# A change to a kernel

A Trainium2 kernel in Tile for eight cores. Each change is traced through the code before it is run; then its result is given, and at the end why.

## The inputs

From the reference program:

~~~python
D_MODEL = 1024
BATCH = 1
SEQ = 2048
DEPTH = 1
DEC_BATCH = 1
DEC_SEQ = 256
PAST_LEN = 128
DA_HEADS = 4
DA_HEAD_DIM = 64
DA_V_DIM = 2 * DA_HEAD_DIM
DA_WIDTH = DA_HEADS * DA_V_DIM
RW_WIDTH = D_MODEL - DA_WIDTH
RW_HEAD = 64
RW_HEADS = RW_WIDTH // RW_HEAD
DECAY_LORA = 64
ICLR_LORA = 64
GATE_LORA = 128
D_FF = 4 * D_MODEL
ROPE_THETA = 10000.0
Q_BLOCK = 128
NORM_EPS = 1e-6
LN_X_EPS = 64e-5
DA_QK_COLS = DA_HEADS * 2 * DA_HEAD_DIM
DA_COLS = 2 * DA_QK_COLS + DA_WIDTH
RW_COLS = 3 * RW_WIDTH + DECAY_LORA + ICLR_LORA + GATE_LORA
IN_COLS = DA_COLS + RW_COLS
kernel_name = "hymba_diffattn_birwkv7_encoder"
_first_inputs = setup_float32
_narrow_inputs = setup_float32
~~~

The reference program's inputs, by name, type and shape, before any split over the cores:

~~~text
x_prompt: bfloat16 [1, 2048, 1024]
x_sample: bfloat16 [1, 256, 1024]
norm1_g: bfloat16 [1, 1024]
w_in: bfloat16 [1, 1024, 3328]
q_norm_g: bfloat16 [1, 64]
k_norm_g: bfloat16 [1, 64]
lam_q1: bfloat16 [1, 64]
lam_k1: bfloat16 [1, 64]
lam_q2: bfloat16 [1, 64]
lam_k2: bfloat16 [1, 64]
subln_g: bfloat16 [1, 128]
mu_prev: bfloat16 [1, 1792]
mu_next: bfloat16 [1, 1792]
w0: bfloat16 [1, 2, 512]
w_up: bfloat16 [1, 2, 64, 512]
a0: bfloat16 [1, 2, 512]
a_up: bfloat16 [1, 2, 64, 512]
g_up: bfloat16 [1, 128, 512]
k_k: bfloat16 [1, 512]
k_a: bfloat16 [1, 512]
r_k: bfloat16 [1, 8, 64]
ln_x_g: bfloat16 [1, 512]
ln_x_b: bfloat16 [1, 512]
w_out: bfloat16 [1, 1024, 1024]
norm2_g: bfloat16 [1, 1024]
w_ff1: bfloat16 [1, 1024, 4096]
w_ff2: bfloat16 [1, 4096, 1024]
~~~

## The kernel

This version passes the check below. Parts that the changes do not touch are left out, as marked.

~~~python
import math
from contextlib import ExitStack
import numpy as np
import concourse.bass as bass
from concourse import mybir
from concourse.kernels.custom_comms.mesh import (
    tile_mesh_allgather_device,
    tile_mesh_alltoall_device,
)
F32 = mybir.dt.float32
BF = mybir.dt.bfloat16
FH = mybir.dt.float16
AF = mybir.ActivationFunctionType
OP = mybir.AluOpType
AX = mybir.AxisListType
GROUPS = [list(range(8))]
SHARD = ("core_a", "core_b", "hbm")
CDEC = math.exp(-0.5)
# ... lines 19 to 56 left out
def kernel(tc, ins, outs, dbg=None):
# ... lines 58 to 60 left out
    def dump(name, ap):
        if dbg is not None:
            dbg(nc, name, ap)
# ... lines 64 to 68 left out
    V = nc.vector
    A = nc.scalar
    G = nc.gpsimd
    PE = nc.tensor
    SY = nc.sync
    PEE = mybir.EngineType.PE
    E2 = (slice(0, 64), slice(64, 128))
    base = es.enter_context(tc.tile_pool(name="base", bufs=1))
    psum = es.enter_context(tc.tile_pool(name="psum", bufs=1, space=bass.MemoryType.PSUM))
    def ps(tag, dt=F32, n=512):
        nb = {"s": 3, "pv": 1, "ra": 2, "rb": 2}[tag]
        return psum.tile([128, n], dt, tag=tag, bufs=nb, name="ps_" + tag)
    early = tc.alloc_tile_pool(name="early", bufs=1, side="right")
    am = tc.alloc_tile_pool(name="am", bufs=1)
    mid = tc.alloc_tile_pool(name="mid", bufs=1)
# ... lines 84 to 91 left out
    SY.dma_start(out=xp[:, 0, :], in_=x_pr[bass.ds(p128, 128), :])
    g1b = e0.tile([128, 1024], BF, name="g1b")
    SY.dma_start(out=g1b[:], in_=ins["norm1_g"][0].partition_broadcast(128))
    SY.dma_start(out=xp[:, 1, :], in_=x_pr[bass.ds(p128 + 1024, 128), :])
    SY.dma_start(out=xs[0:32, :], in_=x_sm[bass.ds(p32, 32), :])
    cfh = base.tile([128, 256], FH, name="cfh")
    SY.dma_start(out=cfh[:], in_=cfh_d[:, :])
    for j, (src, off) in enumerate(
        (
            (x_pr, (p128 + 2047) % 2048),
            (x_pr, p128 + 1023),
            (x_sm, (p32 + 255) % 256),
            (x_pr, p128 + 128),
# ... lines 105 to 108 left out
        SY.dma_start(out=xs[32 + j : 33 + j, :], in_=src[bass.ds(off, 1), :])
    perm = cfh[:, 0:128]
    idh = cfh[:, 128:256]
# ... lines 112 to 126 left out
    with nc.allow_non_contiguous_dma("columns"):
        SY.dma_start(out=hmk[:], in_=hm_d[bass.ds(pid, 1), :].partition_broadcast(128))
        for j, nm in ((1, "mu_prev"), (2, "mu_next")):
            src = ins[nm][0]
            SY.dma_start(out=colb[:, j + 4 : j + 7 : 2], in_=src[1536:1792].rearrange("(j c) -> c j", j=2))
        for j, nm in ((1, "mu_prev"), (2, "mu_next")):
            src = ins[nm][0]
# ... lines 134 to 142 left out
        SY.dma_start(out=colb[0:64, 0:1], in_=ins["q_norm_g"][0].unsqueeze(1))
        SY.dma_start(out=colb[64:128, 0:1], in_=ins["k_norm_g"][0].unsqueeze(1))
# ... lines 145 to 157 left out
    SY.dma_start(out=wup[0:64, :, :], in_=ins["w_up"][0][:, :, bass.ds(p64, 64)].rearrange("d r c -> r d c"))
    SY.dma_start(out=wup[64:128, :, :], in_=ins["a_up"][0][:, :, bass.ds(p64, 64)].rearrange("d r c -> r d c"))
    cbf = base.tile([128, 128 + 128 + 64 + 640 + 512], BF, name="cbf")
    SY.dma_start(out=cbf[:], in_=cbf_d[:, :])
    bd1 = cbf[:, 0:128]
    idb = cbf[:, 128:256]
# ... lines 164 to 169 left out
    SY.dma_start(out=rope[:], in_=cs_d[:, :, :])
    gup = base.tile([128, 64], BF, name="gup")
    SY.dma_start(out=gup[:], in_=ins["g_up"][0][:, bass.ds(p64, 64)])
    lnb_ = base.tile([128, 2, 64], BF, name="lnb_")
    SY.dma_start(out=lnb_[:, 0, :], in_=ins["ln_x_g"][0][bass.ds(p64, 64)].partition_broadcast(128))
    SY.dma_start(out=lnb_[:, 1, :], in_=ins["ln_x_b"][0][bass.ds(p64, 64)].partition_broadcast(128))
    lamb = base.tile([128, 4, 64], BF, name="lamb")
    for j, nm in enumerate(("lam_q1", "lam_k1", "lam_q2", "lam_k2")):
        SY.dma_start(out=lamb[:, j, :], in_=ins[nm][0].partition_broadcast(128))
    def cf(j, r=slice(0, 128)):
        return colf[r, j : j + 1]
    A.preload_act_table_set("natural_log_exp_and_others")
    def rs_pow(out, in_, epsj, rows=slice(0, 128), tmp=None):
        tmp = out if tmp is None else tmp
        A.activation(out=tmp, in_=in_, func=AF.Ln, bias=cf(epsj, rows))
        A.activation(out=out, in_=tmp, func=AF.Exp, scale=-0.5)
    def sigm(out, in_):
        A.activation(out=in_, in_=in_, func=AF.Ln, bias=1.0)
        A.activation(out=out, in_=in_, func=AF.Exp, scale=-1.0)
# ... lines 189 to 197 left out
    def norm_tile(ti):
        n = 128 if ti < 2 else 38
        src = xp[:, ti, :] if ti < 2 else xs[:]
        A.activation(out=sqj[:n, :], in_=src, func=AF.Square, scale=1.0 / 32, accum_out=st[:n, ti : ti + 1])
        rs_pow(st[:n, 3 + ti : 4 + ti], st[:n, ti : ti + 1], 21, slice(0, n))
        V.scalar_tensor_tensor(out=hb[:n, ti, :], in0=src, scalar=st[:n, 3 + ti : 4 + ti], in1=g1b[:n, :], op0=OP.mult, op1=OP.mult)
        for q in range(2):
            pt = ps(("ra", "rb")[q], FH, 4 * n)
# ... lines 206 to 208 left out
            pv = pt[:].rearrange("p (k n) -> p k n", k=4)
# ... lines 210 to 222 left out
    V.tensor_copy(out=colf[:, 0:16], in_=colb[:])
    V.tensor_scalar(out=colf[0:64, 0:1], in0=colf[0:64, 0:1], scalar1=0.125, scalar2=None, op0=OP.mult)
    for j in range(4):
        V.tensor_tensor(out=colf[:, 16 + j : 17 + j], in0=colf[:, 1 + 2 * j : 2 + 2 * j], in1=colf[:, 2 + 2 * j : 3 + 2 * j], op=OP.add)
    V.tensor_scalar(out=colf[:, 16:20], in0=colf[:, 16:20], scalar1=-1.0, scalar2=1.0, op0=OP.mult, op1=OP.add)
    V.tensor_scalar(out=colf[:, 9:11], in0=colf[:, 9:11], scalar1=-1.0, scalar2=None, op0=OP.mult)
    V.tensor_scalar(out=colf[:, 20:21], in0=colf[:, 12:13], scalar1=-1.0, scalar2=1.0, op0=OP.mult, op1=OP.add)
# ... lines 230 to 233 left out
    for j in range(2):
        pt = ps("s")
        for hm_, c0, n in ((hmA, 0, 128), (hmB, 128, 160), (hmC, 288, 6)):
            for k in range(8):
                PE.matmul(pt[:, c0 : c0 + n], w_l[:, k, j * 128 : j * 128 + 128], hm_[:, k, :], start=(k == 0), stop=(k == 7))
        A.copy(out=zl[:, j, 1:261].rearrange("p (t f) -> p t f", t=2)[:, :, 0:128], in_=pt[:, 0:256].rearrange("p (t f) -> p t f", t=2))
        A.copy(out=zl[:, j, 261:293], in_=pt[:, 256:288])
        V.tensor_tensor(out=zl[:, j, 0:261:130], in0=pt[:, 288:291], in1=hmk[:, 0:3], op=OP.mult)
        V.tensor_tensor(out=zl[:, j, 129:260:130], in0=pt[:, 291:293], in1=hmk[:, 3:5], op=OP.mult)
        V.tensor_tensor(out=zl[:, j, 293:294], in0=pt[:, 293:294], in1=hmk[:, 5:6], op=OP.mult)
        m_ = ml[:, j, :]
        jj = 2 + j
        V.tensor_scalar(out=m_, in0=zl[:, j, 1:293], scalar1=cf(16 + jj), scalar2=None, op0=OP.mult)
        V.scalar_tensor_tensor(out=m_, in0=zl[:, j, 0:292], scalar=cf(1 + 2 * jj), in1=m_, op0=OP.mult, op1=OP.add)
        V.scalar_tensor_tensor(out=m_, in0=zl[:, j, 2:294], scalar=cf(2 + 2 * jj), in1=m_, op0=OP.mult, op1=OP.add)
        le = e0.tile([128, 292], F32, tag="le", name="le")
        if j == 0:
            A.activation(out=le[0:64, :], in_=ml[0:64, 0, :], func=AF.Exp, scale=2.0)
            sigm(le[0:64, :], le[0:64, :])
            V.tensor_scalar(out=ml[0:64, 0, :], in0=le[0:64, :], scalar1=-2.0, scalar2=1.0, op0=OP.mult, op1=OP.add)
        else:
            A.activation(out=le[:], in_=m_, func=AF.Exp, scale=-1.0)
            sigm(m_, le[:])
    tile_mesh_allgather_device(tc, lg[:], ml[:], "R p j f -> S p R j f", replica_groups=GROUPS)
# ... lines 258 to 279 stand in the diff
    zal = mid.tile([128, 36, 64], BF, name="zal")
    oa = [base.tile([128, 8, 128], BF, name="oa%d" % t) for t in range(2)]
    orw = base.tile([128, 8, 2, 64], BF, name="orw")
    osm = base.tile([32, 8, 192], BF, name="osm")
    osw = base.tile([128, 2, 64], BF, name="osw")
    lamt = base.tile([128, 2, 64], F32, name="lamt")
    G.tensor_tensor(out=lamt[:, 0, :], in0=lamb[:, 0, :], in1=lamb[:, 1, :], op=OP.mult)
    G.tensor_tensor(out=lamt[:, 1, :], in0=lamb[:, 2, :], in1=lamb[:, 3, :], op=OP.mult)
    lams = base.tile([128, 4], F32, name="lams")
    V.tensor_reduce(out=lams[:, 0:2], in_=lamt[:], axis=AX.X, op=OP.add)
    A.activation(out=lams[:, 0:2], in_=lams[:, 0:2], func=AF.Exp)
    V.tensor_tensor(out=lams[:, 2:3], in0=lams[:, 1:2], in1=lams[:, 0:1], op=OP.subtract)
    V.tensor_scalar(out=lams[:, 2:3], in0=lams[:, 2:3], scalar1=0.2, scalar2=None, op0=OP.subtract)
    neglam = lams[:, 2:3]
    e0.release()
    tr = tc.alloc_tile_pool(name="tr", bufs=1)
# ... lines 296 to 303 left out
    def seg_l(i, rows):
        if i < 2:
            return lg[rows, 4 * i : 4 * i + 4, 0, 0:128]
        if i < 4:
            return lg[rows, 4 * i - 8 : 4 * i - 4, 0, 130:258]
        return lg[rows, :, 0, 260:292]
    def proj(wt, i, n, m, tag="s"):
        pt = ps(tag)
        for k in range(8):
            PE.matmul(as_seg(pt[:m, :n], i), wt[:, k, :], seg_rhs(i, k), start=(k == 0), stop=(k == 7))
        return pt
    def zoff(i):
        return 2 + SEGS[i][0] + (2 if i == 4 else 0)
    def inproj(i):
        s0, n = SEGS[i]
        for j, (nm, wt, m) in enumerate((("rk", w_rk, 128), ("v", w_vv, 64))):
            pt = proj(wt, i, n, m)
            A.copy(out=Z[nm][:, zoff(i) : zoff(i) + n], in_=pt[:m, :n])
    def qkproj(i):
        s0, n = SEGS[i]
        pq = proj(w_qk, i, n, 128)
        sq = tr.tile([128, 512], BF, tag="sqk", name="sqk")
# ... lines 326 to 332 stand in the diff
        pr = ps("s")
        PE.matmul(pr[:, :n], perm, xn[:, :n], start=True, stop=True)
        r0 = s0 if i < 4 else 0
        t1 = tr.tile([128, 512], FH, tag="kk", name="kk")
        t2 = tr.tile([128, 512], FH, tag="ak", name="ak")
        V.tensor_tensor(out=t1[:, :n], in0=pr[:, :n], in1=rope[:, 1, r0 : r0 + n], op=OP.mult)
        G.tensor_tensor(out=t2[:, :n], in0=xn[:, :n], in1=rope[:, 0, r0 : r0 + n], op=OP.mult)
        V.tensor_tensor(out=t1[:, :n], in0=t1[:, :n], in1=t2[:, :n], op=OP.add)
        SY.dma_start(out=qaug[0:64, s0 : s0 + n], in_=t1[0:64, :n])
        SY.dma_start(out=kaug[0:64, s0 : s0 + n], in_=t1[64:128, :n])
    def vproj(i):
        b0 = SEGS[i][0] // 128
        nb = SEGS[i][1] // 128
        pt = ps("s")
        for b in range(nb):
            for k in range(8):
                if i < 2:
                    lh = hTA[:, b0 + b, k, :]
                elif i < 4:
                    lh = hTB[:, b0 + b - 8, k, 0:128]
                else:
                    lh = hTs[:, k, b * 128 : b * 128 + 128]
                PE.matmul(pt[:, b * 128 : b * 128 + 128], lh, w_vd[:, k, :], start=(k == 0), stop=(k == 7))
        A.copy(out=vda[:, b0 : b0 + nb, 0:128], in_=pt[:, : nb * 128].rearrange("p (b c) -> p b c", c=128))
    def mix(eng, nm, i, out, j, rows):
        z = Z[nm]
# ... lines 359 to 364 stand in the diff
    def tt(nm, dt=FH, n=512, bufs=None):
        return tr.tile([128, n], dt, tag=nm, name=nm, bufs=bufs)
    def elem(i):
        s0, n = SEGS[i]
        nch = n // 64
        c0 = s0 // 64
        N = slice(0, n)
        mrk = tt("mrk")
        mix(V, "rk", i, mrk[:, N], 0, 128)
        r2 = tt("r2")
        k2 = tt("k2")
        for h in range(2):
            SY.dma_start(out=k2[E2[h], N], in_=mrk[64:128, N])
# ... lines 378 to 384 stand in the diff
        A.activation(out=sg[:, N], in_=pw[:, N], func=AF.Exp, bias=cf(9), scale=-1.0)
        pa = ps("s")
        PE.matmul(as_seg(pa[:, N], i) if i < 4 else pa[:, N].rearrange("p (r f) -> p r f", r=8), wup[64:128, :, :].rearrange("p d c -> p (d c)"), seg_l(i, E2[1]), start=True, stop=True)
        a_ = tt("a_")
        ae = tt("yr", F32)
        A.activation(out=ae[:, N], in_=pa[:, N], func=AF.Exp, bias=cf(10), scale=-1.0)
        sigm(sg[:, N], sg[:, N])
        sigm(a_[:, N], ae[:, N])
        lc = tt("lc", F32)
        V.tensor_tensor_scan(out=lc[:, N], data0=rst[:, N], data1=sg[:, N], initial=0.0, op0=OP.mult, op1=OP.add)
        lo, hi = (0, 32) if i < 4 else (32, 36)
        A.activation(out=gS[0:64, c0 : c0 + nch], in_=lc[0:64, 63:n:64], func=AF.Exp, scale=-CDEC)
# ... lines 397 to 417 stand in the diff
        V.tensor_scalar(out=ak[:, N], in0=a_[:, N], scalar1=cf(12), scalar2=cf(20), op0=OP.mult, op1=OP.add)
        V.tensor_tensor(out=ak[:, N], in0=ak[:, N], in1=k2[:, N], op=OP.mult)
        V.tensor_tensor(out=a_[:, N], in0=a_[:, N], in1=kk[:, N], op=OP.mult)
        pb = tt("pb", BF)
        G.tensor_tensor(out=pb[:, N], in0=r2[:, N], in1=ak[:, N], op=OP.mult)
        ra = tr.tile([128, 2, 512], BF, tag="RA", name="RA", bufs=3)
        bt = tt("Bt", BF, bufs=3)
        kt = tt("Kt", BF, bufs=3)
        V.tensor_tensor(out=ra[:, 1, N], in0=kk[:, N], in1=ea[:, N], op=OP.mult)
        V.tensor_tensor(out=bt[:, N], in0=a_[:, N], in1=ek[:, N], op=OP.mult)
        V.tensor_tensor(out=kt[:, N], in0=ak[:, N], in1=ek[:, N], op=OP.mult)
        V.tensor_tensor(out=ra[:, 0, N], in0=r2[:, N], in1=er[:, N], op=OP.mult)
        nb = n // 128
        b0 = s0 // 128
        pv_ = ps("s", FH, 1024)
        for b in range(nb):
            PE.transpose(pv_[:, b * 64 : b * 64 + 64], mv[:, b * 128 : b * 128 + 128], idh[:64, :64])
        A.copy(out=vt[:, b0 : b0 + nb, :], in_=pv_[:, : nb * 64].rearrange("p (b c) -> p b c", c=64))
        pbn = ps("s")
        for b in range(nb):
            PE.matmul(pbn[:, b : b + 1], pb[:, b * 128 : b * 128 + 128], colb[:, 13:14], start=True, stop=True)
        V.tensor_copy(out=bon[:, b0 : b0 + nb], in_=pbn[:, :nb])
        return ra, bt, kt
# ... lines 441 to 453 stand in the diff
            t_ = g["n"]
            g["RH"] = tr.tile([128, 2, 2, 128], BF, tag="RH%d" % t_, name="RH")
            g["TK"] = tr.tile([128, 2, 2, 2, 64], BF, tag="TK%d" % t_, name="TK")
            g["S"] = tr.tile([128, 2, 2, 192], BF, tag="S%d" % t_, name="Sb")
            g["X"] = tr.tile([128, 2, 2, 192], BF, tag="X%d" % t_, name="Xb")
            G.tensor_copy(out=g["X"][:, :, :, 128:192], in_=i64.unsqueeze(1).unsqueeze(1).broadcast_to([128, 2, 2, 64]))
            for bi in range(2):
                lb = g["gi"] * 2 + bi
                tok = slice(lb * 128, lb * 128 + 128)
                for d in range(2):
                    sc = ps(("ra", "rb")[d])
                    dr = E2[d]
                    for e in range(2):
                        ch = slice(lb * 128 + e * 64, lb * 128 + e * 64 + 64)
                        er = E2[e]
                        PE.matmul(sc[er, :].rearrange("p (a b) -> p a b", a=2)[:, :, 0:64], bt[dr, ch], ra[dr, :, ch], start=True, stop=True)
                        PE.matmul(sc[er, 64:192].rearrange("p (a b) -> p a b", a=2), kt[dr, ch], ra[dr, :, ch], start=True, stop=True)
                        PE.matmul(sc[er, 192:256], ra[dr, 1, ch], bt[dr, ch], start=True, stop=True)
                    V.tensor_tensor(out=g["X"][:, bi, d, 0:128], in0=sc[:, 192:320], in1=mask[d][:, 192:320], op=OP.mult)
                    V.tensor_tensor(out=g["S"][:, bi, d, :], in0=sc[:, 0:192], in1=mask[d][:, 0:192], op=OP.mult)
                pt = ps("ra", BF, 1024)
                PE.transpose(pt[:, 0:128], ra[:, 1, tok], idb)
                PE.transpose(pt[:, 128:256], bt[:, tok], idb)
                PE.transpose(pt[:, 256:384], kt[:, tok], idb)
                A.activation(out=g["RH"][:, bi, :, 0:64], in_=pt[:, 0:128].rearrange("p (d j) -> p d j", d=2), func=AF.Copy, scale=-1.0)
                evac(g["TK"][:, bi, :, :, :].rearrange("p a d j -> p (a d j)"), pt[:, 128:384])
            cur = {}
            for bi in range(2):
                for d in range(2):
                    for e in range(2):
                        x = g["X"][E2[e], bi, d, :]
                        cur[bi, d, e] = (x[:, 0:64], x[:, 64:128], x[:, 128:192], x[:, 64:192])
            g["cur"] = cur
        def makv(g):
            bk = [ps("ra"), ps("rb")]
            for bi in range(2):
                for d in range(2):
                    for e in range(2):
                        er = E2[e]
                        PE.matmul(bk[e][er, (bi * 2 + d) * 64 : (bi * 2 + d) * 64 + 64], g["S"][er, bi, d, 128:192], vt[er, g["gb"] + bi, :], start=True, stop=True)
            for e in range(2):
                er = E2[e]
                evac(g["RH"][er, :, :, 64:128], bk[e][er, 0:256].rearrange("p (b d c) -> p b d c", b=2, d=2))
        def level(g, lv):
            wd = (192, 192, 192, 192, 128, 64)[lv]
            cur = g["cur"]
            bk = [ps("ra"), ps("rb")]
            nx = [tr.tile([128, 2, 192], BF, tag="L%d%d%d" % (g["n"], lv % 2, p), name="Lv") for p in range(2)]
            with tc.manual_schedule(engines={PEE}):
                for bi in range(2):
                    for u in range(2):
                        for p in range(2):
                            d, e = (u, p) if lv % 2 == 0 else (p, u)
                            X, XT, TT_, XTT = cur[bi, d, e]
                            qr = E2[u]
                            pr = E2[p]
                            o = bk[p][qr, bi * wd : (bi + 1) * wd]
                            if lv == 5:
                                PE.matmul(o, X, TT_, start=True, stop=False)
                                PE.matmul(o, i64[pr, :], TT_, start=False, stop=True)
                            elif lv == 4:
                                PE.matmul(o[:, 0:64], XT, X, start=True, stop=True)
                                PE.matmul(o[:, 64:128], X, TT_, start=True, stop=False)
                                PE.matmul(o[:, 64:128], i64[pr, :], TT_, start=False, stop=True)
                            else:
                                PE.matmul(o[:, 0:64], XT, X, start=True, stop=True)
                                PE.matmul(o[:, 64:192], X, XTT, start=True, stop=True)
                                PE.matmul(o[:, 128:192], i64[pr, :], TT_, start=False, stop=True, skip_group_check=True)
                            t_ = nx[p][qr, bi, :]
                            if lv == 5:
                                cur[bi, d, e] = t_[:, 0:64]
                            elif lv == 4:
                                cur[bi, d, e] = (t_[:, 0:64], None, t_[:, 64:128], None)
                            else:
                                cur[bi, d, e] = (t_[:, 0:64], t_[:, 64:128], t_[:, 128:192], t_[:, 64:192])
            for p in range(2):
                evac(nx[p][:, :, 0:wd], bk[p][:, 0 : 2 * wd].rearrange("p (b c) -> p b c", b=2))
        def tx(g):
            bk = [ps("ra"), ps("rb")]
            for bi in range(2):
                for d in range(2):
                    for e in range(2):
                        er = E2[e]
                        PE.matmul(bk[e][er, (bi * 2 + d) * 128 : (bi * 2 + d) * 128 + 128], g["cur"][bi, d, e], g["RH"][er, bi, d, :], start=True, stop=True)
            g["WU"] = tr.tile([128, 2, 2, 128], BF, tag="WU%d" % g["n"], name="WU")
            for e in range(2):
                er = E2[e]
                evac(g["WU"][er, :, :, :], bk[e][er, 0:512].rearrange("p (b d c) -> p b d c", b=2, d=2))
        def pqy(g):
            bk = [ps("ra"), ps("rb")]
            S, wu, TK, gb, i, gi, ra = g["S"], g["WU"], g["TK"], g["gb"], g["i"], g["gi"], g["ra"]
            with tc.manual_schedule(engines={PEE}):
                for bi in range(2):
                    blk = gb + bi
                    for d in range(2):
                        dr = E2[d]
                        sl = bi if d == 0 else 1 - bi
                        for e in range(2):
                            er = E2[e]
# ... lines 553 to 557 left out
                            PE.matmul(oP, i64[er, :], i64[er, :], start=False, stop=True)
                            PE.matmul(oQ, TK[er, bi, 1, d, :], vt[er, blk, :], start=True, stop=False)
                            PE.matmul(oQ, TK[er, bi, 0, d, :], wu[er, bi, d, 64:128], start=False, stop=True)
                    for e in range(2):
                        er = E2[e]
                        o = bk[e][er, 384 + bi * 64 : 448 + bi * 64]
                        for d in range(2):
                            PE.matmul(o, S[er, bi, d, 64:128], vt[er, blk, :], start=(d == 0), stop=False)
                            PE.matmul(o, S[er, bi, d, 0:64], wu[er, bi, d, 64:128], start=False, stop=(d == 1))
            lo, hi = (0, 32) if i < 4 else (32, 36)
            for e in range(2):
                for d in range(2):
                    dr = E2[d]
                    f0 = gb * 2 + e if d == 0 else lo + hi - 1 - ((gb + 1) * 2 + e)
                    dst = pq_[dr, f0 : f0 + 3 : 2, d * 64 : d * 64 + 64 + (128 - 64 * d)]
                    if d == 0:
                        dst = pq_[dr, f0 : f0 + 3 : 2, :].rearrange("p s (q c) -> p s q c", c=64)[:, :, 0:3:2, :]
                    else:
                        dst = pq_[dr, f0 : f0 + 3 : 2, 64:192].rearrange("p s (q c) -> p s q c", c=64)
                    evac(dst, bk[e][dr, 128:384].rearrange("p (q s c) -> p s q c", q=2, s=2))
                rr = ra[:, 0, gi * 256 : gi * 256 + 256].rearrange("p (b f) -> p b f", b=2)[:, :, e * 64 : e * 64 + 64]
                ro = reff[:, gb * 128 : gb * 128 + 256].rearrange("p (b f) -> p b f", b=2)[:, :, e * 64 : e * 64 + 64]
# ... lines 580 to 598 stand in the diff
        for s in range(a, b):
            pz = ps("ra")
            with tc.manual_schedule(engines={PEE}):
                PE.matmul(pz[:, 0:64], idb, pq_[:, s, 128:192], start=True, stop=False)
                PE.matmul(pz[:, 0:64], pq_[:, s, 0:128], zst[:, s, :], start=False, stop=True)
            V.tensor_scalar(out=zst[:, s + 1, :], in0=pz[:, 0:64], scalar1=gS[:, s : s + 1], scalar2=None, op0=OP.mult)
    def align(lo, hi):
        G.tensor_copy(out=zal[0:64, lo:hi, :], in_=zst[0:64, lo:hi, :])
        rev = slice(hi - 1, None if lo == 0 else lo - 1, -1)
        V.tensor_copy(out=zal[64:128, lo:hi, :], in_=zst[64:128, rev, :])
    def post(i):
# ... lines 610 to 612 left out
        pz = ps("rb")
        pg = ps("ra")
# ... lines 615 to 627 left out
        N = slice(0, nb)
        def t3(nm, dt=F32):
            return tr.tile([128, 512], dt, tag=nm, name=nm)[:, 0:256].rearrange("p (b c) -> p b c", c=64)
# ... lines 631 to 635 left out
        V.tensor_tensor(out=y[:, N, :], in0=pz[:, : nb * 64].rearrange("p (b c) -> p b c", c=64), in1=y0[:, bs, :], op=OP.add)
        s_ = tr.tile([128, 16], F32, tag="pst", name="pst")
        V.tensor_reduce(out=s_[:, 0:nb], in_=y[:, N, :], axis=AX.X, op=OP.add)
        V.tensor_scalar(out=s_[:, 0:nb], in0=s_[:, 0:nb], scalar1=1.0 / 64, scalar2=None, op0=OP.mult)
        V.tensor_tensor(out=y[:, N, :], in0=y[:, N, :], in1=bc(s_[:, 0:nb]), op=OP.subtract)
        y2 = t3("lc")
        A.activation(out=y2[:, N, :], in_=y[:, N, :], func=AF.Square, scale=0.125)
        V.tensor_reduce(out=s_[:, 4 : 4 + nb], in_=y2[:, N, :], axis=AX.X, op=OP.add)
        rs_pow(s_[:, 8 : 8 + nb], s_[:, 4 : 4 + nb], 23)
        V.tensor_tensor(out=y[:, N, :], in0=y[:, N, :], in1=bc(s_[:, 8 : 8 + nb]), op=OP.mult)
        V.tensor_tensor(out=y[:, N, :], in0=y[:, N, :], in1=bc2(lnb_[:, 0, :]), op=OP.mult)
        vb = t3("sg")
        G.tensor_tensor(out=vb[:, N, :], in0=vt[:, bs, :], in1=bc(bon[:, bs]), op=OP.mult)
        G.tensor_tensor(out=vb[:, N, :], in0=vb[:, N, :], in1=bc2(lnb_[:, 1, :]), op=OP.add)
        V.tensor_tensor(out=y[:, N, :], in0=y[:, N, :], in1=vb[:, N, :], op=OP.add)
        oo = orw[:, b0 % 8 : b0 % 8 + 4, b0 // 8, :] if i < 4 else osw[:]
        V.tensor_tensor(out=oo, in0=pg[:, : nb * 64].rearrange("p (b c) -> p b c", c=64), in1=y[:, N, :], op=OP.mult)
        if i == 4:
            for b in range(2):
                for s4 in range(4):
                    SY.dma_start(out=osm[:, b * 4 + s4, 128:192], in_=osw[s4 * 32 : s4 * 32 + 32, b, :])
    for i in (0, 1, 2, 3, 4):
        inproj(i)
    G.tensor_copy(out=gss[:].rearrange("p (r f) -> p r f", r=8), in_=lg[:, :, 1, 260:292])
# ... lines 660 to 668 stand in the diff
    early.release()
# ... lines 670 to 685 stand in the diff
        mx = attp.tile([128, 4, 4], F32, tag="mx", name="mx", bufs=2)
        nkc = (nk + 511) // 512
        kc = min(nk, 512)
        for qb in range(nqb):
            for c in range(nkc):
                pt = ps("s")
                PE.matmul(pt[:, :kc], qaug[:, q0 + qb * 128 : q0 + qb * 128 + 128], kaug[:, k0 + c * 512 : k0 + c * 512 + kc], start=True, stop=True)
                V.tensor_reduce(out=mx[:, qb, c : c + 1], in_=pt[:, :kc], axis=AX.X, op=OP.max)
        nm = attp.tile([128, 4], F32, tag="nm", name="nm", bufs=2)
        nmh = attp.tile([128, 4], FH, tag="nmh", name="nmh", bufs=2)
        V.tensor_reduce(out=nm[:, :nqb], in_=mx[:, :nqb, :nkc], axis=AX.X, op=OP.max)
        V.tensor_scalar(out=nmh[:, :nqb], in0=nm[:, :nqb], scalar1=-1.0, scalar2=None, op0=OP.mult)
        pm = ps("pv")
        for qb in range(nqb):
            PE.matmul(pm[64:65, qb * 128 : qb * 128 + 128], nmh[:, qb : qb + 1], idh, start=True, stop=True)
        V.tensor_copy(out=qaug[64:65, q0 : q0 + nq], in_=pm[64:65, :nq])
        nkt = nk // 128
        P = attp.tile([128, 16, 512], BF, tag="P", name="P", bufs=2)
        for k in range(nkt):
            pt = ps("s")
            PE.matmul(pt[:, :nq], kaug[:, k0 + k * 128 : k0 + k * 128 + 128], qaug[:, q0 : q0 + nq], start=True, stop=True)
            A.activation(out=P[:, k, :nq], in_=pt[:, :nq], func=AF.Exp)
        ql = 128 if nk > 256 else 32
        for qi in range(nq // ql):
            po = ps("pv")
            for k in range(nkt):
                PE.matmul(po[:ql, 0:129], P[:, k, qi * ql : qi * ql + ql], vda[:, kb0 + k, 0:129], start=(k == 0), stop=(k == nkt - 1))
            rc = attp.tile([128, 1], F32, tag="rc", name="rc", bufs=4)
# ... lines 714 to 734 stand in the diff
    g2b = wf.tile([128, 1024], BF, name="g2b")
    sub = wf.tile([128, 128], BF, name="sub")
    sm = wf.tile([128, 64], F32, name="sm")
    SY.dma_start(out=sub[:], in_=ins["subln_g"][0].partition_broadcast(128))
    SY.dma_start(out=xr[:, 0, :], in_=x_pr[bass.ds(p128, 128), :])
# ... lines 740 to 749 stand in the diff
    def w2load(pool, c):
        t_ = pool.tile([128, 32, 256], BF, name="w2_%d" % c)
        SY.dma_start(out=t_[:], in_=w2src[:, :, c * 256 : (c + 1) * 256])
        w2.append(t_)
# ... lines 754 to 813 stand in the diff
    w2load(wf2, 3)
    ogp = tc.alloc_tile_pool(name="ogp", bufs=1, side="right")
    ob = xr
    for pc in range(4):
        for mh in range(2):
            m = 2 * pc + mh
            pu = ps("s")
            for k in range(32):
                PE.matmul(pu[:, 0:288], w2[pc][:, k, mh * 128 : mh * 128 + 128], u2[:, k, :], start=(k == 0), stop=(k == 31))
            ft = ogp.tile([128, 288], BF, tag="ft", name="ft", bufs=2)
            A.copy(out=ft[:], in_=pu[:, 0:288])
# ... lines 825 to 831 stand in the diff
        pcs = slice(pc * 256, pc * 256 + 256)
        og = ogp.tile([128, 8, 2, 256], BF, tag="og", name="og", bufs=1)
        ogs = ogp.tile([32, 8, 256], BF, tag="ogs", name="ogs", bufs=1)
        tile_mesh_allgather_device(tc, ogs[:], ob[0:32, 2, pcs], "R p f -> S p R f", replica_groups=GROUPS)
        tile_mesh_allgather_device(tc, og[:], ob[:, 0:2, pcs], "R p t f -> S p R t f", replica_groups=GROUPS)
        SY.dma_start(out=outs[1][0][:, pcs].rearrange("(r p) d -> p r d", p=32), in_=ogs[:])
        for t in range(2):
            SY.dma_start(out=outs[0][0][t * 1024 : t * 1024 + 1024, pcs].rearrange("(r p) d -> p r d", p=128), in_=og[:, :, t, :])
    ogp.release()
    w2p.release()
    wo_p.release()
    wf2.release()
    wf.release()
    am.release()
    es.close()
~~~

## The check

Each version is built for the chip and then run in the instruction-level simulator with its race detector on. The run must end, and the outputs must be finite and agree with the reference within bounds. A version can fail by a data race, a semaphore race, a deadlock, NaN or inf, wrong values, a read of memory that it has not written, or a refusal by the build. The simulator fills memory that was never written with NaN and refuses most reads of bytes that still belong to an earlier tile. Tile gives a tile its slot at its first write; tiles of one tag take their slots in the order in which the code first writes them, while other ready work may be reordered; a deadlock over slots is found when the kernel is built. The race detector takes semaphore waits and drains, with what follows from them, as order. Queue order serves between TensorE's matmuls and transposes, except in the row-tile case below; on another engine it does not order a compute instruction's write after an earlier compute instruction's read, whatever the distance. It also counts as data races, when nothing orders them, two engines on one PSUM bank and 32-partition quadrant, reads included; two matmuls from different row tiles of one tiling mode into one bank and quadrant; and two Pool instructions in which different Q7 cores both read or both write the same 16 partitions, the cores being counted from each operand's start partition. A wait on an engine's compute instruction covers its earlier compute instructions. Most reads of SBUF or PSUM bytes last written under another tensor's name are refused, padding included.

## Change 1, to the kernel above

~~~diff
--- before.py
+++ after.py
@@ -258,22 +258,22 @@
     G.tensor_copy(out=hTs[:].rearrange("p k (r f) -> p k r f", r=8), in_=hTB[:, :, :, 128:160].rearrange("p r k f -> p k r f"))
     Z = {}
     for nm, rows in (("rk", 128), ("v", 64)):
-        Z[nm] = early.tile([rows, 2312], FH, name="z_" + nm)
+        Z[nm] = mid.tile([rows, 2312], FH, name="z_" + nm)
         for c in (0, 2050, 2308):
             G.memset(Z[nm][:, c : c + 2], 0.0)
     gss = mid.tile([128, 256], FH, name="gss")
     vt = mid.tile([128, 18, 64], BF, name="vt")
     qaug = am.tile([128, T], FH, name="qaug")
     kaug = am.tile([128, T], FH, name="kaug")
-    G.memset(qaug[64:128, :], 0.0)
-    G.memset(kaug[64:128, :], 0.0)
-    G.memset(kaug[64:65, :], 1.0)
+    V.memset(qaug[64:128, :], 0.0)
+    V.memset(kaug[64:128, :], 0.0)
+    V.memset(kaug[64:65, :], 1.0)
     vda = am.tile([128, 18, 130], BF, name="vda")
     G.memset(vda[:, :, 128:129], 1.0)
     y0 = mid.tile([128, 18, 64], F32, name="y0")
     reff = mid.tile([128, T], BF, name="reff")
     pq_ = mid.tile([128, 36, 192], BF, name="pq_")
-    G.memset(pq_[:, :, 0:128], 0.0)
+    V.memset(pq_[:, :, 0:128], 0.0)
     gS = mid.tile([128, 36], F32, name="gS")
     bon = mid.tile([128, 18], F32, name="bon")
     zst = mid.tile([128, 36, 64], BF, name="zst")
@@ -326,7 +326,7 @@
         A.activation(out=sq[:, :n], in_=pq[:, :n], func=AF.Square, scale=0.125)
         pss = ps("pv")
         PE.matmul(pss[:, :n], bd1, sq[:, :n], start=True, stop=True)
-        lnv = tr.tile([128, 512], F32, tag="lnk", name="lnk")
+        lnv = tr.tile([128, 512], F32, tag="yr", name="yr")
         rs_pow(lnv[:, :n], pss[:, :n], 21)
         xn = tr.tile([128, 512], FH, tag="mrk", name="mrk")
         V.scalar_tensor_tensor(out=xn[:, :n], in0=pq[:, :n], scalar=cf(0), in1=lnv[:, :n], op0=OP.mult, op1=OP.mult)
@@ -359,6 +359,13 @@
         n = SEGS[i][1]
         o = zoff(i)
         r = slice(0, rows)
+        if eng is G:
+            tmp = tr.tile([64, 512], FH, tag="mvt", name="mvt")[:, 0:n]
+            G.tensor_scalar(out=out, in0=z[:, o : o + n], scalar1=cf(16 + j, r), scalar2=None, op0=OP.mult)
+            for q in range(2):
+                G.tensor_scalar(out=tmp, in0=z[:, o - 1 + 2 * q : o - 1 + 2 * q + n], scalar1=cf(1 + q + 2 * j, r), scalar2=None, op0=OP.mult)
+                G.tensor_tensor(out=out, in0=out, in1=tmp, op=OP.add)
+            return
         eng.tensor_scalar(out=out, in0=z[:, o : o + n], scalar1=cf(16 + j, r), scalar2=None, op0=OP.mult)
         eng.scalar_tensor_tensor(out=out, in0=z[:, o - 1 : o - 1 + n], scalar=cf(1 + 2 * j, r), in1=out, op0=OP.mult, op1=OP.add)
         eng.scalar_tensor_tensor(out=out, in0=z[:, o + 1 : o + 1 + n], scalar=cf(2 + 2 * j, r), in1=out, op0=OP.mult, op1=OP.add)
@@ -378,7 +385,7 @@
         for h in range(2):
             SY.dma_start(out=r2[E2[h], N], in_=mrk[0:64, N])
         mv = tr.tile([64, 512], FH, tag="mv", name="mv")
-        mix(V, "v", i, mv[:, N], 1, 64)
+        mix(G, "v", i, mv[:, N], 1, 64)
         pw = ps("s")
         PE.matmul(as_seg(pw[:, N], i) if i < 4 else pw[:, N].rearrange("p (r f) -> p r f", r=8), wup[0:64, :, :].rearrange("p d c -> p (d c)"), seg_l(i, E2[0]), start=True, stop=True)
         sg = tt("sg", F32)
@@ -397,21 +404,21 @@
         ne = nch - 1 if c0 + nch == hi else nch
         sl0 = lo + hi - 2 - (c0 + ne - 1)
         A.activation(out=gS[64:128, sl0 : sl0 + ne], in_=lc[64:128, (ne - 1) * 64 + 63 :: -64], func=AF.Exp, scale=-CDEC)
-        yr = tt("yr", F32)
-        V.scalar_tensor_tensor(out=yr[:, N], in0=sg[:, N], scalar=cf(26), in1=lc[:, N], op0=OP.mult, op1=OP.add)
-        V.scalar_tensor_tensor(out=lc[:, N], in0=sg[:, N], scalar=cf(27), in1=lc[:, N], op0=OP.mult, op1=OP.add)
+        ew = tt("ew", BF)
+        A.activation(out=ew[:, N], in_=sg[:, N], func=AF.Exp, scale=CDEC)
+        V.tensor_tensor(out=lc[64:128, N], in0=lc[64:128, N], in1=sg[64:128, N], op=OP.subtract)
         sqk = tt("sqk", BF)
         A.activation(out=sqk[:, N], in_=k2[:, N], func=AF.Square, scale=cf(11))
         pss = ps("s")
         PE.matmul(pss[:, N], bd1, sqk[:, N], start=True, stop=True)
-        lnk = tt("lnk", F32)
+        lnk = tt("sg", F32)
         rs_pow(lnk[:, N], pss[:, N], 22)
         er = tt("er", BF)
         ea = tt("ea", BF)
         ek = tt("ek", BF)
-        A.activation(out=er[:, N], in_=yr[:, N], func=AF.Exp, scale=cf(24))
-        A.activation(out=ek[:, N], in_=yr[:, N], func=AF.Exp, scale=cf(25))
-        A.activation(out=ea[:, N], in_=lc[:, N], func=AF.Exp, scale=cf(24))
+        A.activation(out=er[:, N], in_=lc[:, N], func=AF.Exp, scale=cf(24))
+        A.activation(out=ek[:, N], in_=lc[:, N], func=AF.Exp, scale=cf(25))
+        V.tensor_tensor(out=ea[:, N], in0=er[:, N], in1=ew[:, N], op=OP.mult)
         kk = tt("kk")
         V.scalar_tensor_tensor(out=kk[:, N], in0=k2[:, N], scalar=cf(11), in1=lnk[:, N], op0=OP.mult, op1=OP.mult)
         ak = tt("ak")
@@ -441,13 +448,13 @@
     evac_n = [0]
     def evac(out, in_):
         evac_n[0] += 1
-        if evac_n[0] % 5 in (1, 3):
+        if evac_n[0] % 8 in (1, 4, 6):
             V.tensor_copy(out=out, in_=in_)
         else:
             A.copy(out=out, in_=in_)
     def rwbatch(groups):
         st_ = []
-        for ng, (i, gi, (ra, bt, kt)) in enumerate(groups):
+        for ng, i, gi, (ra, bt, kt) in groups:
             st_.append(dict(n=ng % 4, i=i, gi=gi, ra=ra, bt=bt, kt=kt, gb=SEGS[i][0] // 128 + gi * 2))
         def scores(g):
             ra, bt, kt = g["ra"], g["bt"], g["kt"]
@@ -580,19 +587,10 @@
                 V.tensor_tensor(out=ro, in0=bk[e][:, 0:128].rearrange("p (b f) -> p b f", b=2), in1=rr, op=OP.add)
                 er = E2[e]
                 evac(y0[er, gb : gb + 2, :], bk[e][er, 384:512].rearrange("p (b c) -> p b c", b=2))
-        for a in range(0, len(st_), 4):
-            sub_ = st_[a : a + 4]
-            for g in sub_:
-                scores(g)
-            for g in sub_:
-                makv(g)
-            for lv in range(6):
-                for g in sub_:
-                    level(g, lv)
-            for g in sub_:
-                tx(g)
-            for g in sub_:
-                pqy(g)
+        return [
+            [lambda g=g: scores(g), lambda g=g: makv(g)] + [lambda g=g, lv=lv: level(g, lv) for lv in range(6)] + [lambda g=g: tx(g), lambda g=g: pqy(g)]
+            for g in st_
+        ]
     def chain(lo, hi, a, b):
         if a == lo:
             G.memset(zst[:, lo, :], 0.0)
@@ -660,9 +658,6 @@
     tl = {}
     tl[0] = elem(0)
     tl[3] = elem(3)
-    rwbatch([(0, 0, tl[0]), (3, 1, tl[3]), (0, 1, tl[0]), (3, 0, tl[3])])
-    for i in (4, 1, 2):
-        tl[i] = elem(i)
     for i in range(5):
         qkproj(i)
         vproj(i)
@@ -670,16 +665,44 @@
     wo_p = tc.alloc_tile_pool(name="wo_p", bufs=1, side="right")
     w_o = wo_p.tile([128, 8, 1024], BF, name="w_o")
     SY.dma_start(out=w_o[:], in_=ins["w_out"][0].rearrange("(k p) c -> p k c", p=128))
-    chain(0, 32, 0, 7)
-    rwbatch([(4, 0, tl[4]), (1, 0, tl[1]), (2, 1, tl[2]), (1, 1, tl[1]), (2, 0, tl[2])])
-    chain(32, 36, 32, 35)
-    align(32, 36)
-    post(4)
-    chain(0, 32, 7, 31)
-    align(0, 32)
-    for i in (0, 1, 2, 3):
-        post(i)
-    tr_done = [False]
+    rp = [wo_p.tile([128, 8, 128], BF, name="rp%d" % t) for t in range(2)]
+    rrw = wo_p.tile([128, 8, 2, 64], BF, name="rrw")
+    rsm = wo_p.tile([32, 8, 192], BF, name="rsm")
+    order = [(0, 0), (3, 1), (0, 1), (3, 0), (4, 0), (1, 0), (2, 1), (1, 1), (2, 0)]
+    start = [0, 0, 1, 1, 10, 10, 11, 11, 16]
+    start = [0, 1, 2, 4, 10, 11, 12, 14, 20]
+    elem_at = {1: 4, 4: 1, 9: 2}
+    chain_after = {1: (0, 32, 0, 4), 3: (0, 32, 4, 7), 4: (32, 36, 32, 35), 6: (0, 32, 7, 12), 8: (0, 32, 12, 31)}
+    progs = {}
+    done = set()
+    step = 0
+    while len(done) < len(order):
+        if step in elem_at:
+            tl[elem_at[step]] = elem(elem_at[step])
+        for gidx, (i, gi) in enumerate(order):
+            k = step - start[gidx]
+            if k < 0 or k >= 10:
+                continue
+            if k == 0:
+                progs[gidx] = rwbatch([(gidx, i, gi, tl[i])])[0]
+            with tc.high_priority():
+                progs[gidx][k]()
+            if k == 9:
+                done.add(gidx)
+                if gidx in chain_after:
+                    with tc.high_priority():
+                        chain(*chain_after[gidx])
+                if gidx == 4:
+                    align(32, 36)
+                    post(4)
+        step += 1
+    with tc.high_priority():
+        align(0, 32)
+        for i in (0, 1, 2, 3):
+            post(i)
+    tr.release()
+    mid.release()
+    tile_mesh_alltoall_device(tc, rrw[:], orw[:], "R p S t c -> S p R t c", replica_groups=GROUPS)
     attp = tc.alloc_tile_pool(name="attp", bufs=1, side="right")
     def attn(q0, nq, k0, nk, kb0):
         nqb = nq // 128
@@ -714,21 +737,9 @@
             V.reciprocal(out=rc[:ql, :], in_=po[:ql, 128:129])
             qb = q0 // 128 + qi
             oo = oa[qb // 8][:, qb % 8, :] if nk > 256 else osm[:, qi, 0:128]
-            V.tensor_scalar(out=oo, in0=po[:ql, 0:128], scalar1=rc[:ql, :], scalar2=None, op0=OP.mult)
-    attn(2048, 256, 2048, 256, 16)
-    for g in range(4):
-        attn(g * 512, 512, 0, 2048, 0)
-    dump("qaug", qaug[:])
-    dump("kaug", kaug[:])
-    dump("y0", y0[:])
-    dump("zst", zst[:])
-    dump("osm", osm[:])
-    dump("vt", vt[:])
-    tr.release()
-    mid.release()
+            A.activation(out=oo, in_=po[:ql, 0:128], func=AF.Copy, scale=rc[:ql, :])
     wf = tc.alloc_tile_pool(name="wf", bufs=1)
     x1 = wf.tile([128, 3, 1024], F32, name="x1")
-    mt = wf.tile([128, 8, 288], BF, name="mt")
     h2T = wf.tile([128, 8, 288], FH, name="h2T")
     u2 = wf.tile([128, 32, 288], BF, name="u2")
     xr = wf.tile([128, 3, 1024], BF, name="xr")
@@ -740,10 +751,76 @@
     SY.dma_start(out=xr[:, 1, :], in_=x_pr[bass.ds(p128 + 1024, 128), :])
     SY.dma_start(out=xr[0:32, 2, :], in_=x_sm[bass.ds(p32, 32), :])
     SY.dma_start(out=g2b[:], in_=ins["norm2_g"][0].partition_broadcast(128))
+    G.tensor_scalar(out=sub[:], in0=sub[:], scalar1=0.8, scalar2=None, op0=OP.mult)
     wf1 = tc.alloc_tile_pool(name="wf1", bufs=1)
-    w1 = wf1.tile([128, 8, 4096], BF, name="w1")
+    w1 = []
     for c in range(4):
-        SY.dma_start(out=w1[:, :, c * 1024 : (c + 1) * 1024], in_=ins["w_ff1"][0][:, c * 1024 : (c + 1) * 1024].rearrange("(k p) c -> p k c", p=128))
+        w1.append(wf1.tile([128, 8, 1024], BF, name="w1_%d" % c))
+        SY.dma_start(out=w1[c][:], in_=ins["w_ff1"][0][:, c * 1024 : (c + 1) * 1024].rearrange("(k p) c -> p k c", p=128))
+    attn(2048, 256, 2048, 256, 16)
+    tile_mesh_alltoall_device(tc, rsm[:], osm[:], "R p S c -> S p R c", replica_groups=GROUPS)
+    attn(0, 512, 0, 2048, 0)
+    attn(512, 512, 0, 2048, 0)
+    tile_mesh_alltoall_device(tc, rp[0][:], oa[0][:], "R p S c -> S p R c", replica_groups=GROUPS)
+    attn(1024, 512, 0, 2048, 0)
+    attn(1536, 512, 0, 2048, 0)
+    tile_mesh_alltoall_device(tc, rp[1][:], oa[1][:], "R p S c -> S p R c", replica_groups=GROUPS)
+    TC = {0: 0, 2: 128, 1: 160}
+    def front(ti):
+        n = 128 if ti < 2 else 32
+        tcs = slice(TC[ti], TC[ti] + n)
+        def src(r):
+            return rp[ti][:, r, :] if ti < 2 else rsm[:, r, 0:128]
+        od = wf.tile([128, 4, 128], F32, tag="od", name="od")
+        mx_ = wf.tile([128, 1024], BF, tag="mxd", name="mxd")
+        for h in range(4):
+            V.scalar_tensor_tensor(out=od[:n, h, :], in0=src(2 * h + 1), scalar=neglam[:n], in1=src(2 * h), op0=OP.mult, op1=OP.add)
+        o_ = ti * 16
+        for h in range(4):
+            A.activation(out=mx_[:n, h * 128 : h * 128 + 128], in_=od[:n, h, :], func=AF.Square, scale=128**-0.5, accum_out=sm[:n, o_ + h : o_ + h + 1])
+        rs_pow(sm[:n, o_ + 4 : o_ + 8], sm[:n, o_ : o_ + 4], 21, slice(0, n))
+        for h in range(4):
+            V.scalar_tensor_tensor(out=mx_[:n, h * 128 : h * 128 + 128], in0=od[:n, h, :], scalar=sm[:n, o_ + 4 + h : o_ + 5 + h], in1=sub[:n, :], op0=OP.mult, op1=OP.mult)
+        rwsrc = rrw[:, :, ti, :] if ti < 2 else rsm[:, :, 128:192]
+        G.tensor_copy(out=mx_[:n, 512:1024].rearrange("p (r c) -> p r c", r=8), in_=rwsrc)
+        mt = wf.tile([128, 8, 128], BF, tag="mt", name="mt")
+        for q in range(2):
+            pt = ps("rb", BF, 1024)
+            for k in range(4):
+                PE.transpose(pt[:, k * n : k * n + n], mx_[:n, (q * 4 + k) * 128 : (q * 4 + k + 1) * 128], idb[:n, :n])
+            evac(mt[:, q * 4 : q * 4 + 4, 0:n], pt[:, : 4 * n].rearrange("p (k n) -> p k n", k=4))
+        for hf in range(2):
+            po = ps("ra")
+            for k in range(8):
+                PE.matmul(po[:n, :], mt[:, k, 0:n], w_o[:, k, hf * 512 : hf * 512 + 512], start=(k == 0), stop=(k == 7))
+            V.tensor_tensor(out=x1[:n, ti, hf * 512 : hf * 512 + 512], in0=po[:n, :], in1=xr[:n, ti, hf * 512 : hf * 512 + 512], op=OP.add)
+        h2 = wf.tile([128, 1024], FH, tag="mxd", name="h2")
+        A.activation(out=h2[:n, :], in_=x1[:n, ti, :], func=AF.Square, scale=1.0 / 32, accum_out=sm[:n, o_ + 12 : o_ + 13])
+        rs_pow(sm[:n, o_ + 13 : o_ + 14], sm[:n, o_ + 12 : o_ + 13], 21, slice(0, n))
+        V.scalar_tensor_tensor(out=h2[:n, :], in0=x1[:n, ti, :], scalar=sm[:n, o_ + 13 : o_ + 14], in1=g2b[:n, :], op0=OP.mult, op1=OP.mult)
+        for q in range(2):
+            pt = ps("rb", FH, 1024)
+            for k in range(4):
+                PE.transpose(pt[:, k * n : k * n + n], h2[:n, (q * 4 + k) * 128 : (q * 4 + k + 1) * 128], idh[:n, :n])
+            evac(h2T[:, q * 4 : q * 4 + 4, tcs], pt[:, : 4 * n].rearrange("p (k n) -> p k n", k=4))
+    def ff1(c0, n, nm):
+        m = 0
+        while m < 32:
+            mm = min(nm, 32 - m)
+            pu = ps("ra")
+            for j in range(mm):
+                mj = m + j
+                for k in range(8):
+                    PE.matmul(pu[:, j * n : j * n + n], w1[mj // 8][:, k, (mj % 8) * 128 : (mj % 8) * 128 + 128], h2T[:, k, c0 : c0 + n], start=(k == 0), stop=(k == 7))
+            pv = pu[:, 0 : mm * n].rearrange("p (j n) -> p j n", j=mm)
+            ur = wf.tile([128, 512], FH, tag="ur", name="ur")
+            uv = ur[:, 0 : mm * n].rearrange("p (j n) -> p j n", j=mm)
+            A.activation(out=uv, in_=pv, func=AF.Relu)
+            V.tensor_tensor(out=u2[:, m : m + mm, c0 : c0 + n], in0=uv, in1=uv, op=OP.mult)
+            m += mm
+    front(2)
+    front(0)
+    ff1(0, 160, 3)
     attp.release()
     w2 = []
     w2src = ins["w_ff2"][0].rearrange("(k p) c -> p k c", p=128)
@@ -754,60 +831,9 @@
     w2p = tc.alloc_tile_pool(name="w2p", bufs=1, side="right")
     w2load(w2p, 0)
     w2load(w2p, 1)
-    exr = tc.alloc_tile_pool(name="exr", bufs=1, side="right")
-    rp = [exr.tile([128, 8, 128], BF, name="rp%d" % t) for t in range(2)]
-    rrw = exr.tile([128, 8, 2, 64], BF, name="rrw")
-    rsm = exr.tile([32, 8, 192], BF, name="rsm")
-    tile_mesh_alltoall_device(tc, rrw[:], orw[:], "R p S t c -> S p R t c", replica_groups=GROUPS)
-    tile_mesh_alltoall_device(tc, rsm[:], osm[:], "R p S c -> S p R c", replica_groups=GROUPS)
-    for t in range(2):
-        tile_mesh_alltoall_device(tc, rp[t][:], oa[t][:], "R p S c -> S p R c", replica_groups=GROUPS)
-    V.tensor_scalar(out=sub[:], in0=sub[:], scalar1=0.8, scalar2=None, op0=OP.mult)
-    for ti in (2, 0, 1):
-        n = 128 if ti < 2 else 32
-        def src(r):
-            return rp[ti][:, r, :] if ti < 2 else rsm[:, r, 0:128]
-        od = exr.tile([128, 4, 128], F32, tag="od", name="od")
-        mx_ = exr.tile([128, 1024], BF, tag="mxd", name="mxd")
-        for h in range(4):
-            V.scalar_tensor_tensor(out=od[:n, h, :], in0=src(2 * h + 1), scalar=neglam[:n], in1=src(2 * h), op0=OP.mult, op1=OP.add)
-        sj = exr.tile([128, 128], F32, tag="sj", name="sj")
-        o_ = ti * 16
-        for h in range(4):
-            A.activation(out=sj[:n, :], in_=od[:n, h, :], func=AF.Square, scale=128**-0.5, accum_out=sm[:n, o_ + h : o_ + h + 1])
-        rs_pow(sm[:n, o_ + 4 : o_ + 8], sm[:n, o_ : o_ + 4], 21, slice(0, n))
-        for h in range(4):
-            V.scalar_tensor_tensor(out=mx_[:n, h * 128 : h * 128 + 128], in0=od[:n, h, :], scalar=sm[:n, o_ + 4 + h : o_ + 5 + h], in1=sub[:n, :], op0=OP.mult, op1=OP.mult)
-        rwsrc = rrw[:, :, ti, :] if ti < 2 else rsm[:, :, 128:192]
-        A.copy(out=mx_[:n, 512:1024].rearrange("p (r c) -> p r c", r=8), in_=rwsrc)
-        for q in range(2):
-            pt = ps(("ra", "rb")[q], BF, 1024)
-            for k in range(4):
-                PE.transpose(pt[:, k * n : k * n + n], mx_[:n, (q * 4 + k) * 128 : (q * 4 + k + 1) * 128], idb[:n, :n])
-            evac(mt[:, q * 4 : q * 4 + 4, ti * 128 : ti * 128 + n], pt[:, : 4 * n].rearrange("p (k n) -> p k n", k=4))
-        for hf in range(2):
-            po = ps("s")
-            for k in range(8):
-                PE.matmul(po[:n, :], mt[:, k, ti * 128 : ti * 128 + n], w_o[:, k, hf * 512 : hf * 512 + 512], start=(k == 0), stop=(k == 7))
-            V.tensor_tensor(out=x1[:n, ti, hf * 512 : hf * 512 + 512], in0=po[:n, :], in1=xr[:n, ti, hf * 512 : hf * 512 + 512], op=OP.add)
-        h2 = exr.tile([128, 1024], FH, tag="h2", name="h2")
-        A.activation(out=h2[:n, :], in_=x1[:n, ti, :], func=AF.Square, scale=1.0 / 32, accum_out=sm[:n, o_ + 12 : o_ + 13])
-        rs_pow(sm[:n, o_ + 13 : o_ + 14], sm[:n, o_ + 12 : o_ + 13], 21, slice(0, n))
-        V.scalar_tensor_tensor(out=h2[:n, :], in0=x1[:n, ti, :], scalar=sm[:n, o_ + 13 : o_ + 14], in1=g2b[:n, :], op0=OP.mult, op1=OP.mult)
-        for q in range(2):
-            pt = ps(("ra", "rb")[q], FH, 1024)
-            for k in range(4):
-                PE.transpose(pt[:, k * n : k * n + n], h2[:n, (q * 4 + k) * 128 : (q * 4 + k + 1) * 128], idh[:n, :n])
-            evac(h2T[:, q * 4 : q * 4 + 4, ti * 128 : ti * 128 + n], pt[:, : 4 * n].rearrange("p (k n) -> p k n", k=4))
+    front(1)
+    ff1(160, 128, 4)
     dump("x1", x1[:, 0:2, :])
-    exr.release()
-    for m in range(32):
-        pu = ps("s")
-        for k in range(8):
-            PE.matmul(pu[:, 0:288], w1[:, k, m * 128 : m * 128 + 128], h2T[:, k, :], start=(k == 0), stop=(k == 7))
-        ur = wf.tile([128, 288], FH, tag="ur", name="ur", bufs=2)
-        A.activation(out=ur[:], in_=pu[:, 0:288], func=AF.Relu)
-        V.tensor_tensor(out=u2[:, m, :], in0=ur[:], in1=ur[:], op=OP.mult)
     wf1.release()
     wf2 = tc.alloc_tile_pool(name="wf2", bufs=1)
     w2load(wf2, 2)
@@ -825,7 +851,7 @@
             pt = ps("ra", BF, 1024)
             for ti in range(3):
                 n = 128 if ti < 2 else 32
-                PE.transpose(pt[:n, ti * 128 : ti * 128 + 128], ft[:, ti * 128 : ti * 128 + n], idb)
+                PE.transpose(pt[:n, ti * 128 : ti * 128 + 128], ft[:, TC[ti] : TC[ti] + n], idb)
             ms = slice(m * 128, m * 128 + 128)
             V.tensor_tensor(out=ob[:, 0:2, ms], in0=pt[:, 0:256].rearrange("p (t c) -> p t c", t=2), in1=x1[:, 0:2, ms], op=OP.add)
             V.tensor_tensor(out=ob[0:32, 2, ms], in0=pt[0:32, 256:384], in1=x1[0:32, 2, ms], op=OP.add)
~~~

### Trace

1. The diff in order.
- `Z[nm]` moves from `early` to `mid`. Four memsets (`qaug`, `kaug` twice, `pq_`) move from G to V.
- `qkproj`: tag `lnk` becomes `yr`. `mix` gains a G form with tag `mvt`, and `mv` uses it.
- `elem`: `yr` goes; `ew` appears, `lc` is changed in place, `lnk` takes tag `sg`, and `ea` is a product.
- `evac` uses modulus 8. `rwbatch` returns ten closures per group.
- Main loop: a staggered schedule over `order`, `start`, `elem_at`, `chain_after`. PSUM tags `ra`/`rb`, SBUF tags `RA`/`Bt`/`Kt` (3 slots), and `RH`, `TK`, `S`, `X`, `L`, `WU` by `n`.
- `rp`, `rrw`, `rsm` move to `wo_p`. `tr` and `mid` are released before attention, whose normalisation goes to A.
- The tail becomes `front(ti)` and `ff1`, with `w1` in four tiles and the column map `TC`.

2. `Z` after `early.release()`. `elem(4)`, `elem(1)`, `elem(2)` now run after that release and read `Z` through `mix`. `Z` is in `mid`, released after the last `post`. They also read `lg` and `wup`, whose allocations are left out. `mid` grows by 2 × 2312 × 2 = 9248 bytes and `early` shrinks by as much. Nothing printed fails.

3. `mix` on G. Are the taps right? q=0 reads `o-1` with `cf(1+2*j)`; q=1 reads `o+1` with `cf(2+2*j)`, as the V form does. Operands are 64 rows from partition 0, all in SBUF, so each Pool core keeps its own 16 partitions and PSUM is not touched. Closed.

4. Decay algebra. The old form was `yr = cf(26)*sg + lc`, `lc' = cf(27)*sg + lc`. The new one subtracts `sg` from rows 64:128 only, so `er` uses lc forward and lc−sg backward. `ea = er * exp(CDEC*sg)` gives exp(−C(lc−sg)) forward and exp(C·lc) backward, the exclusive sums required, if `cf(24)` is −C and +C by half (its lines are left out). The largest exponent is about 0.607 × 64 = 39, finite in bf16. `gS` reads `lc` before the in-place change, which Tile orders. `lnk` takes the `sg` slot after the last reads of `sg`. Closed.

5. Tags by `n`. The effective list is `start = [0, 1, 2, 4, 10, 11, 12, 14, 20]`; the list above it is overwritten. A group spans ten steps: g0 0–9, g1 1–10, g2 2–11, g3 4–13, g4 10–19, g5 11–20, g6 12–21, g7 14–23, g8 20–29. With `n=ng % 4`, g4 follows g0 (10 after 9), g5 follows g1 (11 after 10), g6 follows g2 (12 after 11), g7 follows g3 (14 after 13), g8 follows g4 (20 after 19). No `RH`, `X` or `L` tile is wanted early. Closed.

6. Tags `RA`, `Bt`, `Kt`, `bufs=3`. The tiles are written in the order elem(0), elem(3), elem(4), elem(1), elem(2); the last three come from `elem_at = {1: 4, 4: 1, 9: 2}`. The fourth and fifth tiles need two of the first three slots back. `ra` is read in `scores` and again in `pqy` by `rr = ra[:, 0, ...]`, so an `RA` tile lives until its last group's k=9:
- tl[0]: g0 and g2, last at step 11.
- tl[3]: g1 and g3, last at step 13.
- tl[4]: g4, last at step 19.

7. Does elem(1), coded at step 4, block on this? It takes tl[0]'s slot after g2's `pqy` at step 11. Its first reader is g5's `scores`, also at step 11. The loop runs `gidx` upward, so g2's `pqy` is coded before g5's `scores`. Work coded between steps 4 and 11 needs tl[0], tl[3], tl[4] only, and `elem` uses PSUM tag `s`, not `ra`/`rb`. elem(1) waits while the groups go on. Closed for this tile.

8. Does elem(2), coded at step 9, get a slot in time? With elem(1) in one returned slot, elem(2)'s `ra` needs a second. The candidates are tl[3], returned by g3's `pqy` at 4 + 9 = step 13, and tl[4], returned at step 19. Its first reader is g6 = `(2, 1)`, whose `scores` runs at step 12, one step before g3's `pqy`.

9. Can g3's `pqy` run ahead of g6's `scores`? Both use PSUM tag `ra`: `sc = ps(("ra", "rb")[d])` in `scores`, `bk = [ps("ra"), ps("rb")]` in `pqy`. Tiles of one tag are first written in code order. At step 12 the order is g3 k=8, g4 k=2, g5 k=1, g6 k=0; at step 13 g3 k=9 comes first. So g6's `sc` must have its first write before g3's `bk[0]` has its own. That first write is `PE.matmul(sc[er, :]..., bt[dr, ch], ra[dr, :, ch], ...)`, with `ra` from elem(2). The chain is:
- g6's first `sc` write needs elem(2)'s `ra` data;
- elem(2)'s first `ra` write needs the slot of tl[3] (or of tl[4]);
- tl[3]'s slot needs g3's `pqy`, which reads that `ra`;
- g3's `pqy` writes a PSUM `ra` tile that comes after g6's `sc`.
This closes into a cycle.

10. Does any way out exist? The tl[4] slot comes from g4's `pqy` at step 19, whose `ra` tile is also coded after g6's `sc`. Two PSUM buffers for `ra` do not help, since the order of first writes is the obstacle. `tc.high_priority()` covers g3's and g6's closures alike, and priority does not lift the order within a tag. `Bt` and `Kt` of tl[3] are last read in g3's `scores` at step 4, so they return in time; `RA` alone is stuck. If elem(2) got tl[0]'s slot, elem(1) would lack one, but elem(1) is first in order. No exit is found.

11. The rest of the loop. `chain(0, 32, 0, 4)` follows g1 and needs forward chunks 0–3 from g0 and backward slots from segment 3's second half, g1: present. `chain(0, 32, 7, 12)` follows g6 and takes chunks 8–11 from g5 and the mirror 20–23 from g6: present. These are data-consistent, but the second comes after the cycle.

12. Space in the tail. `wo_p` gains 4096 + 2048 + 3072 = 9216 bytes. The old peak held `exr` (about 15.5 KiB) beside `w2p` and `wf1`; the new one has no `exr` and roughly 1 KiB more in `wf`. Smaller; closed.

13. `front`/`ff1`. `TC` gives 0:128, 128:160, 160:288. `ff1(0, 160, 3)` uses 480 columns of a bank and `ff1(160, 128, 4)` uses 512. `front(2)` and `front(0)` write columns 0:160 of `h2T` before `ff1(0, 160, 3)`, `front(1)` writes the rest, and the last transposes use `TC[ti]`. `rsm`, `rp`, `rrw` are filled by the all-to-alls coded before their readers. `A.activation(... AF.Copy, scale=rc)` reads PSUM and writes SBUF; the Trainium skill's ScalarE page allows a per-partition scale. No fault seen.

14. Weighing. The only fault found is the slot cycle of steps 8 to 10: elem(2)'s `RA` waits for g3's `pqy`, g3's `pqy` waits in tag order behind g6's `scores`, and g6's `scores` waits for elem(2). It follows from the numbers in `start` and from `bufs=3`, independent of timing, and shows when the kernel is built. The forecast is a deadlock.

Verdict before the run: it deadlocks (chance of passing: 10 in 100).

### Result

The version deadlocked.

~~~text
concourse.bass_interp.DeadlockException: Deadlock detected!
Tile RA_2083 (needed by I-2089, InstTensorTensor from kernel.py::436) is waiting for a slot of tag 'RA' (without tag= or offset=, a tile's tag is its name) of pool 'tr' (bufs=3); all of that tag's slots are held by RA_1069, RA_1383, RA_640.
Tile sg_4523 (needed by I-4524, InstTensorTensor from kernel.py::646) is waiting for a slot of tag 'sg' (without tag= or offset=, a tile's tag is its name) of pool 'tr' (bufs=1); all of that tag's slots are held by sg_3614.
If the tiles on a line above must be live at the same time, raise bufs= for their tag or give some of them another tag.
Core 0, ins I-2662, InstMatmult from kernel.py::476 deadlocked waiting for instruction I-2086, InstTensorTensor from kernel.py::433 to complete in instruction I-2662
Core 0, ins I-2662, InstMatmult from kernel.py::476 deadlocked waiting for instruction I-2089, InstTensorTensor from kernel.py::436 to complete in instruction I-2662
Core 0, ins I-2663, InstMatmult from kernel.py::477 deadlocked waiting for instruction I-2086, InstTensorTensor from kernel.py::433 to complete in instruction I-2663
Core 0, ins I-2663, InstMatmult from kernel.py::477 deadlocked waiting for instruction I-2089, InstTensorTensor from kernel.py::436 to complete in instruction I-2663
Core 0, ins I-2663, InstMatmult from kernel.py::477 deadlocked waiting for instruction I-2662, InstMatmult from kernel.py::476 to start in instruction I-2663
Core 0, ins I-2664, InstMatmult from kernel.py::478 deadlocked waiting for instruction I-2086, InstTensorTensor from kernel.py::433 to complete in instruction I-2664
Core 0, ins I-2664, InstMatmult from kernel.py::478 deadlocked waiting for instruction I-2662, InstMatmult from kernel.py::476 to start in instruction I-2664
Core 0, ins I-2664, InstMatmult from kernel.py::478 deadlocked waiting for instruction I-2663, InstMatmult from kernel.py::477 to start in instruction I-2664
[cut]
~~~

## Trying a fix

Steps 8 to 10 found this fault. `RA_2083`, written at I-2089, is elem(2)'s tile; `RA_640`, `RA_1069` and `RA_1383` hold the three slots, and I-2662 is the `scores` matmul waiting for that data. A repair must code g3's `pqy` before g6's `scores`; moving g6 needs no more SBUF than now.

~~~diff
--- before.py
+++ after.py
@@ -671,5 +671,5 @@
     order = [(0, 0), (3, 1), (0, 1), (3, 0), (4, 0), (1, 0), (2, 1), (1, 1), (2, 0)]
     start = [0, 0, 1, 1, 10, 10, 11, 11, 16]
-    start = [0, 1, 2, 4, 10, 11, 12, 14, 20]
+    start = [0, 1, 2, 4, 10, 11, 13, 14, 20]
     elem_at = {1: 4, 4: 1, 9: 2}
     chain_after = {1: (0, 32, 0, 4), 3: (0, 32, 4, 7), 4: (32, 36, 32, 35), 6: (0, 32, 7, 12), 8: (0, 32, 12, 31)}
~~~

At step 13 the loop codes g3's last closure before g6's first, so tl[3]'s `RA` slot returns without needing elem(2). g6 then spans 13 to 22, after g2's 11 for its tags; g5 ends at 20, before chain(0, 32, 7, 12). g7 and g8 keep their places, and no tile grows. The waiting `sg_4523` belongs to a later `post` and should follow. The rewritten tail and the left-out lines may still hide a race or a space fault. Chance of passing: 76 in 100.

The patched version passed the check.

The pass confirms that coding g3's `pqy` before g6's `scores` frees the slot, and that the blocked `sg` tile followed from the same cycle. The patch cures the fault for the check, was not run on a chip, and gives up only one step of g6's stagger. The word "must" above is too strict: a fourth `RA` buffer would also break the cycle, because elem(2) would then not need tl[3]'s slot. It costs 2048 bytes per partition, and no run tested whether that fits. The left-out lines hid no second fault here.

## Why change 1 failed

The rule that decides the case is the given one on tiles of one tag: their first writes keep code order. So where a reader of a waiting tile and the last reader of the tile that returns the slot both write tiles of one tag, the first must not stand ahead of the second. The message shows no PSUM tile; that link rests on the rule, and the one-number repair bears it out. Before the change, the first `rwbatch`, with all uses of `tl[0]` and `tl[3]`, was coded before elem(4), elem(1) and elem(2).

On a chip. The build stops while the instructions are being ordered, so no program exists and nothing reaches a chip.

The trace in hindsight. Steps 6, 8 and 9 decided it: the `RA` lifetimes, then `scores` at step 12 against `pqy` at step 13. Step 11 is incomplete: `chain(0, 32, 7, 12)` begins at s=7, which also needs chunk 7 from g2 and mirror chunk 24 from g3; both are finished by step 13. Steps 2 and 4 rest on left-out lines (`lg`, `wup`, `cf(24)`). The patched version keeps the rest of the change, and its pass agrees with step 12 that the tail fits.

To carry over. When batched groups become a staggered schedule, list for each rotating tag the step of a tile's last read, and check that the first reader of the tile taking its slot is coded after that read whenever both readers also write new tiles of one tag, in PSUM or SBUF. Where it is not, change the order or give the rotating tag another slot.
